# A change to a kernel

A Trainium2 kernel in raw Bass. Each change is traced through the code before it is run; then its result is given, and at the end why.

## The inputs

From the reference program:

~~~python
D_MODEL = 1024
BATCH = 1
SEQ = 512
DEPTH = 2
GRID_W = 64
CTX_LEN = 256
D_MIX = D_MODEL
D_FOURIER = D_MIX // 2
FOURIER_GROUPS = 8
FOURIER_GW = D_FOURIER // FOURIER_GROUPS
D_MLSTM = D_MIX - D_FOURIER
MLSTM_HEADS = 4
MLSTM_HD = D_MLSTM // MLSTM_HEADS
N_GATE = 4 * MLSTM_HEADS
D_IN = D_FOURIER + 2 * D_MLSTM + N_GATE
CONV_K = 3
CHUNK = 128
D_FF = 2816
N_MOD = 9
FFN_RES = 0.5
EPS = 1e-6
kernel_name = "hybrid_fourier_mlstm_macaron_dit"
_drawn_inputs = setup_inputs
def setup_inputs(seed: int = 0) -> dict:
    key = jax.random.key(seed)
    ks = jax.random.split(key, 20)
    nrm = lambda k, shape, s: jax.random.normal(k, shape, jnp.float32) * s
    forget_bias = jnp.linspace(3.0, 6.0, MLSTM_HEADS, dtype=jnp.float32)
    gb = nrm(ks[14], (DEPTH, 4, MLSTM_HEADS), 0.1)
    gb = gb + jnp.stack([jnp.zeros_like(forget_bias), forget_bias,
                         jnp.zeros_like(forget_bias), forget_bias])[None]
    return {
        "x": nrm(ks[0], (BATCH, SEQ, D_MODEL), 1.0),
        "c": nrm(ks[1], (BATCH, D_MODEL), 1.0),
        "ctx": nrm(ks[2], (BATCH, CTX_LEN, D_MODEL), 1.0),
        "c_ctx": nrm(ks[3], (D_MODEL,), 1.0),
        "w_ada": nrm(ks[4], (DEPTH, D_MODEL, N_MOD * D_MODEL), 0.5 * D_MODEL ** -0.5),
        "b_ada": nrm(ks[5], (DEPTH, N_MOD * D_MODEL), 0.02),
        "norm_w": 1.0 + nrm(ks[6], (DEPTH, 6, D_MODEL), 0.05),
        "w_ff_in": nrm(ks[7], (DEPTH, 2, D_MODEL, 2 * D_FF), D_MODEL ** -0.5),
        "w_ff_out": nrm(ks[8], (DEPTH, 2, D_FF, D_MODEL), D_FF ** -0.5),
        "w_in": nrm(ks[9], (DEPTH, D_MODEL, D_IN), D_MODEL ** -0.5),
        "w_fmix": nrm(ks[10], (DEPTH, FOURIER_GROUPS, FOURIER_GW, FOURIER_GW), FOURIER_GW ** -0.5),
        "conv_w": nrm(ks[11], (DEPTH, CONV_K, CONV_K, D_MLSTM), (CONV_K * CONV_K) ** -0.5),
        "conv_b": nrm(ks[12], (DEPTH, D_MLSTM), 0.02),
        "w_qkv": nrm(ks[13], (DEPTH, 3, MLSTM_HEADS, MLSTM_HD, MLSTM_HD), MLSTM_HD ** -0.5),
        "gate_b": gb,
        "mlstm_norm_w": 1.0 + nrm(ks[15], (DEPTH, D_MLSTM), 0.05),
        "w_out": nrm(ks[16], (DEPTH, D_MIX, D_MODEL), D_MIX ** -0.5),
    }
def setup_inputs(seed=0):
    import zlib
    import numpy as np
    out = dict(_drawn_inputs(seed))
    spreads = {}
    factors = {'conv_b': 3.072, 'mlstm_norm_w': 4.469}
    for name, (base, spread) in spreads.items():
        noise = np.random.default_rng([zlib.crc32(name.encode()), seed]).standard_normal(out[name].shape)
        drawn = base * np.exp(spread * noise) if base else spread * noise
        out[name] = __import__('jax').numpy.asarray(drawn.astype(out[name].dtype))
    for name, factor in factors.items():
        out[name] = (out[name] * factor).astype(out[name].dtype)
    return out
~~~

## The kernel

This version passes the check below. Parts that the changes do not touch are left out, as marked.

~~~python
from contextlib import ExitStack, contextmanager
import numpy as np
import concourse.bass as bass
from concourse import mybir
F32 = mybir.dt.float32
F32R = mybir.dt.float32r
BF16 = mybir.dt.bfloat16
ALU = mybir.AluOpType
ACT = mybir.ActivationFunctionType
AX_X = mybir.AxisListType.X
P = 128
D = 1024
KC = D // P
# ... lines 14 to 22 left out
SLOT = 2048
# ... lines 24 to 26 left out
START = 1
# ... lines 28 to 121 left out
def build(nc, x_in, w_ada0, w_ada_t, c_row_in, w_ff_in, w_ff_out, w_in, w_gates, w_out, w_qkv, cvec_in, gate_b_in,
          b_col_in, nw_col_in, nw_out_in, convw_in, convb_in, hn_w_in, fmix_in, dft_l_in, dft_c_in, dft_g_in, tri_in, x_out, gate_out_rows, nm_store, out):
    ctx = ExitStack()
    with ctx:
# ... lines 126 to 146 left out
        w_hi, w_lo = ([w_all[:, i, a, :] for i in range(2)] for a in range(2))
        acc = sb("acc", [P, 2, HB])
        junk = sb("junk", [P, D], BF16)
        silu_row = sb("silu_row", [P, 2, D])
# ... lines 151 to 302 left out
        S = {}
        for name in (
            "c_in silu_one row_spread x_late mod_made mod_act early_consts consts pool_consts ada0_used dve_consts "
            "c_late shift_mm shift_read shift_sb shift_cols scale_one xT_sb first_mod first_act first_hi first_lo "
            "w_raw0 w_raw1 w_hi w_lo w_used "
            "ada_raw ada_used c_row silu_row fin_read gate_cols row_mm gate_sb gate_st silu_c "
# ... lines 309 to 375 left out
        def mixer_act(act, sub, split_w, first_out, late_split, load_constants):
# ... lines 377 to 380 left out
            def evac(ch):
                n = n0 + ch // 2 + (1 if ch >= 4 else 0)
                act.wait_ge(S["w_used"], 2 * n + ch % 2 + 1 + START)
# ... lines 384 to 390 left out
            def conv_silu(h):
                act.wait_ge(S["conv"], 4 * m + h + 1)
                nc.scalar.activation(convT[:, h, :], convT[:, h, :], ACT.Silu).then_inc(S["conv_silu"], 1)
            def split(s):
                split_w(n0 + s, (n0 + s) % 2, KC * 16 if s == 2 else SLOT)
# ... lines 396 to 416 left out
            nc.scalar.activation(g_abs, g_abs, ACT.Exp, scale=-1.0).then_inc(S["g_exp"], 1)
# ... lines 418 to 444 left out
            def take(dst, src, scale, signal):
                nc.scalar.activation(dst, src, ACT.Copy, scale=scale).then_inc(S[signal], 1)
            def project(h, a):
                dst, b0 = ((qT, 2), (kT, 4), (ktok, 2), (vtok, 4))[a]
                act.wait_ge(S["qkv_mm"], 4 * (4 * m + h) + a + 1)
                for g in range(2):
# ... lines 451 to 457 left out
                    ins = nc.scalar.activation(to, src, ACT.Copy, scale=float(HD) ** -0.5 if a in (1, 2) else 1.0)
# ... lines 459 to 502 left out
        def mixer_dve(dve, own, sub, split_w, first_out):
# ... lines 504 to 509 left out
            def split(s):
                split_w(n0 + s, (n0 + s) % 2, KC * 16 if s == 2 else SLOT)
# ... lines 512 to 530 left out
            def gates_copy():
                dve.wait_ge(S["w_used"], 2 * (n0 + 3) + START)
# ... lines 533 to 685 left out
            dve.wait_ge(S["w_used"], 2 * (n0 + 7) + START)
# ... lines 687 to 718 left out
        def mixer_pe(pe, sub, turn_late, banks_free):
# ... lines 720 to 724 left out
            def chunk(ch, groups):
                n = n0 + ch // 2 + (1 if ch >= 4 else 0)
                pe.wait_ge(S["w_lo"], n + 1 + START)
# ... lines 728 to 730 left out
                lo = w_lo[n % 2][:].rearrange("p (k n) -> p k n", k=KC)
# ... lines 732 to 751 left out
            pe.wait_ge(S["w_lo"], n + 1 + START)
            hi = w_hi[n % 2][:, 0:KC * 16].rearrange("p (k j) -> p k j", k=KC)
            lo = w_lo[n % 2][:, 0:KC * 16].rearrange("p (k j) -> p k j", k=KC)
# ... lines 755 to 905 left out
                added(h, 0)
                dft(h)
                added(h, 1)
                maxima(h, 1)
                inter(h, 0)
                intra(h, 0)
                inter(h, 1)
                intra(h, 1)
            pe.wait_ge(S["comb"], 2 * HEADS * (m + 1))
        @block.sync
        def _(sp):
            loop = plain_loop(sp)
            def load(n, par, src, width=SLOT, split=None):
                if not isinstance(n, int) or n >= 2:
                    sp.wait_ge(S["w_lo"], n - 1 + START)
                dst = raw[par][:, 0:width] if split is None else raw[par][:].rearrange("p (c n) -> p c n", c=split)
                sp.dma_start(dst, src).then_inc(S[f"w_raw{par}"], 16)
            def unit(count, half, u):
                l, h = divmod(half, HALVES)
                sp.wait_ge(S["ada_used"], 2 * count + START)
                src = w_ada_t[l].rearrange("(h u) p k -> u p h k", u=4)[u, :, h, :]
                sp.dma_start(acc[:].rearrange("p a n -> p (a n)"), src).then_inc(S["ada_raw"], 16)
            def shift(k):
                sp.dma_start(shift_unit(k), w_ada0[k]).then_inc(S["shift_raw"][k], 16)
            def scale(k):
                sp.dma_start(scale_unit(k), w_ada_t[0, KC + k]).then_inc(S["scale_raw"][k], 16)
            def load_x(tiles, name):
                for t in tiles:
                    sp.dma_start(x[:, t, :], x_in[t]).then_inc(S[name], 16)
            def maxima_rows(sub):
                m = sub["mix"]
                sp.wait_ge(S["nm_hi"], m + 1)
                sp.wait_ge(S["nm_lo"], m + 1)
                sp.dma_start(nm_store.rearrange("a r n -> r a n"), hj_all[0:64, :, 0, 0:P].bitcast(F32)).then_inc(S["nm_st"], 16)
                sp.wait_ge(S["nm_st"], 16 * (m + 1))
                sp.wait_ge(S["w_used"], 2 * (sub["slot"] + 7) + START)
                for a in range(2):
                    rows = nm_store[a].rearrange("(d k h) n -> d h k n", d=2, h=HEADS)
                    for d, k0, k1, t0 in ((0, 2, 6, 0), (0, 0, 2, 4), (1, 0, 6, 0)):
                        src = rows[d, :, k0:k1, :] if d == 0 else rows[d, :, k1 - 1::-1, :]
                        p0 = 8 * a + 4 * d
                        dst = xn_lo[p0:p0 + 4, KC - 1, t0 * P:(t0 + k1 - k0) * P].bitcast(F32).rearrange("p (k n) -> p k n", n=P)
                        sp.dma_start(dst, src).then_inc(S["nm_in"], 16)
            sp.dma_start(cvec[:], cvec_in).then_inc(S["c_in"], 16)
            shift(0)
            sp.dma_start(x[:, 0, :], x_in[0]).then_inc(S["x_first"][0], 16)
            shift(1)
            for t in range(1, GT):
                sp.dma_start(x[:, t, :], x_in[t]).then_inc(S["x_first"][t], 16)
            for dst, src in ((b_col[:], b_col_in), (nw_col[:], nw_col_in)):
                sp.dma_start(dst, src).then_inc(S["early_consts"], 16)
            shift(2)
            shift(3)
# ... lines 959 to 971 stand in the diff
                sp.dma_start(dst, src).then_inc(S["consts"], 16)
            for sub in SUBS:
                l, j, n0 = sub["l"], sub["j"], sub["slot"]
                par0 = n0 % 2
                if sub["kind"] == "ffn":
                    for k in range(LEAD):
                        if n0 + k > 1:
                            load(n0 + k, (par0 + k) % 2, w_ff_in[l, j // 2, k])
                    w = w_ff_out[l, j // 2].rearrange("(s c p) n -> s p c n", c=2, p=P)
                    ahead = range(LEAD, FC + LEAD)
                    load(n0 + LEAD, (par0 + LEAD) % 2, w_ff_in[l, j // 2, 0])
                    for k in ahead:
                        if k + 1 in ahead:
                            load(n0 + k + 1, (par0 + k + 1) % 2, w_ff_in[l, j // 2, k + 1 - LEAD])
                        if k == LEAD and sub["fast"] and sub["st"]:
                            sp.wait_ge(S["xs"], sub["xn"])
                            for t in range(NT):
                                sp.dma_start(x_out[t], x[:, t, :]).then_inc(S["xs_out"], 16)
                        if k == FC + LEAD - 1:
                            load(n0 + sub["in_slots"], (par0 + sub["in_slots"]) % 2, w[0], split=2)
                        if sub["fast"] and k >= 2 * LEAD:
                            for what in sub["units_in"][k - 2 * LEAD]:
                                unit(*what)
                else:
                    src = w_in[l].rearrange("(k p) n -> p k n", p=P)
                    for s in range(7):
                        if s == 2:
                            load(n0 + 2, par0, w_gates[l], KC * 16)
                        else:
                            c0 = (D // 2, 3 * D // 4, 0, 0, D // 4, D, 5 * D // 4)[s]
                            load(n0 + s, (par0 + s) % 2, src[:, :, c0:c0 + 256], split=KC)
                    w = w_out[l].rearrange("(s c p) n -> s p c n", c=2, p=P)
                for g in range(len(sub["groups"])):
                    pb = (n0 + sub["in_slots"] + g * sub["k_slots"]) % 2
                    held = None
                    for s, n, par, what, st in out_steps(sub, g, loop, 0):
                        if sub["kind"] == "mix" or g or not isinstance(s, int) or s:
                            load(n, (pb + par) % 2, w[s], split=2)
                        if sub["fast"] and g == 0 and isinstance(s, int) and s == 1:
                            sp.wait_ge(S["prod"], 6 * ST * (sub["st"] + 1) - 1)
                            if sub["st"]:
                                sp.wait_ge(S["xs_out"], 16 * NT * sub["st"])
                            for t in range(NT):
                                sp.dma_start(x[:, t, :], (x_out if sub["st"] else x_in)[t]).then_inc(S["x_back"], 16)
                        if sub["kind"] == "mix" and g == 0 and s == 1:
                            maxima_rows(sub)
                        if held is not None:
                            unit(*held)
                        held = what
            for p_ in range(NTL):
                sp.wait_ge(S["x_new"], SUBS[-1]["y"] + p_ + 1)
                sp.dma_start(out[p_], x[:, p_, :]).then_inc(S["out_dma"], 16)
            sp.wait_ge(S["out_dma"], 16 * NTL)
        @block.gpsimd
        def _(pool):
# ... lines 1027 to 1082 left out
            def sums(sub, q, par, first=False, second=False):
# ... lines 1084 to 1087 left out
                if second:
                    pool.wait_ge(S["w_used"], 2 * (sub["slot"] + 2 * LEAD) + START)
# ... lines 1090 to 1098 left out
            pool.wait_ge(S["w_lo"], START)
            nc.gpsimd.tensor_tensor(w_lo[0][:, 0:SLOT], raw[0][:], w_hi[0][:, 0:SLOT].bitcast(F32), ALU.subtract).then_inc(S["w_lo"], 1)
# ... lines 1101 to 1116 left out
        def _(act):
            loop = plain_loop(act)
            def split_w(n, par, width=SLOT):
                if isinstance(n, int) and n >= N_SLOTS:
                    return
                act.wait_ge(S[f"w_raw{par}"], n * 8 + (16 - 8 * par))
                if not isinstance(n, int) or n >= 2:
                    act.wait_ge(S["w_used"], n * 2 - 2 + START)
                nc.scalar.activation(w_hi[par][:, 0:width], raw[par][:, 0:width], ACT.Copy).then_inc(S["w_hi"], 1)
            def hj(sub, g, c, hs, b):
# ... lines 1127 to 1133 left out
                act.wait_ge(S["w_used"], hs - 3 + START)
# ... lines 1135 to 1153 left out
            def prenorm_stat(xi, t, i):
                nc.scalar.activation(dummy, x[:, t, :], ACT.Square, scale=1.0 / 32,
# ... lines 1156 to 1158 left out
            def prenorm_scale(xi, t, i):
                act.wait_ge(S["rs2"], xi + 1)
                nc.scalar.activation(ys(i), x[:, t, :], ACT.Copy, scale=stat[:, i, 5:6]).then_inc(S["xs"], 1)
# ... lines 1162 to 1165 left out
            def mean_square(yi, i, src):
                nc.scalar.activation(dummy, src, ACT.Square, scale=1.0 / 32, accum_out=stat[:, i, 0:1]).then_inc(S["y_sq"], 1)
# ... lines 1168 to 1172 left out
            def square_y(sub, g, i):
# ... lines 1174 to 1176 left out
                else:
                    act.wait_ge(S["w_used"], 2 * n_end + START)
# ... lines 1179 to 1186 left out
            def to_mixer(prev, sub):
# ... lines 1188 to 1194 left out
                split_w(n0 + 1, (n0 + 1) % 2)
                late_scale(prev, sub, 1)
                late_split(prev, sub, 0)
                late_stat(prev, sub, 2)
                late_scale(prev, sub, 2)
            def load_constants(sub):
                l, j = sub["l"], sub["j"]
                if sub["kind"] == "mix":
                    act.wait_ge(S["xn_done"], sub["xn"])
                    act.dma_start(qkv_w, w_qkv[l].rearrange("a h d e -> d a h e")).then_inc(S["mix_const"], 16)
                    for dst, src in ((fmix_w, fmix_in[l]), (dft_g, dft_g_in), (tri, tri_in)):
                        act.dma_start(dst, src).then_inc(S["mix_const"], 16)
            def gate_store(sub, b):
                act.wait_ge(S["row_mm"], sub["gate"] + 1)
                if sub["fast"]:
                    act.wait_ge(S["h_done"], sub["proj"] + sub["in_slots"])
                if sub["y"]:
                    act.wait_ge(S["x_new"], sub["y"])
                rows = gate_row[0:2 * KC, 0, 0:P]
                nc.scalar.activation(rows, ps[0:2 * KC, b, 0:P], ACT.Copy).then_inc(S["gate_sb"], 1)
                act.wait_ge(S["gate_sb"], sub["gate"] + 1)
                act.dma_start(gate_out_rows, rows).then_inc(S["gate_st"], 16)
            def gate_load(sub):
                act.wait_ge(S["gate_st"], 16 * (sub["gate"] + 1))
                src = gate_out_rows.rearrange("(k s) p -> s k p", s=2)
                for s in range(2):
                    act.dma_start(gate_row[:, s, :].rearrange("q (k p) -> q k p", p=P), src[s:s + 1].to_broadcast([P, KC, P])).then_inc(S["gate_in"], 16)
            def first_out(sub):
                nb = sub["slot"] + sub["in_slots"]
                for c in range(2):
                    hj(sub, 0, c, 2 * nb + c, nb % 2 * 2 + c)
            act.dma_start(silu_row[0:1, 0], c_row_in[:, 0]).then_inc(S["c_row"], 16)
            act.wait_ge(S["c_in"], 16)
            nc.scalar.activation(silu_c[:], cvec[:], ACT.Silu).then_inc(S["silu_c"], 1)
            act.wait_ge(S["c_row"], 16)
            nc.scalar.activation(silu_row[0:1, 0], silu_row[0:1, 0], ACT.Silu).then_inc(S["silu_one"], 1)
            def turned_copy(t):
                act.wait_ge(S["xT"], t + 1)
                b = first_bank(t)
                nc.scalar.activation(xT_first[:, :, t * P:(t + 1) * P], ps[:, b:b + 2, :].rearrange("p b (c w) -> p (b c) w", w=P),
                                     ACT.Copy).then_inc(S["xT_sb"], 1)
            def first_stat(t):
                act.wait_ge(S["x_first"][t], 16)
                prenorm_stat(t, t, t)
            act.wait_ge(S["row_spread"], 1)
            nc.scalar.activation(silu_row[:, 0, :], psum_tile(1), ACT.Copy).then_inc(S["silu_row"], 1)
            act.wait_ge(S["pool_consts"], 2)
            first_stat(0)
            first_stat(1)
            prenorm_scale(0, 0, 0)
            first_stat(2)
            prenorm_scale(1, 1, 1)
            prenorm_scale(2, 2, 2)
            turned_copy(0)
# ... lines 1249 to 1256 stand in the diff
                part = xT_first[:, k, :]
# ... lines 1258 to 1265 stand in the diff
                    b, col, _, wd = part
                    ins = nc.scalar.activation(gate_out(sub, f, part), ps[:, s * 4 + b, col:col + wd], ACT.Silu)
                ins.then_inc(S["silu"], 1)
            def lead(prev, sub):
                n0, late = sub["slot"], sub["late"]
                par0, x0 = n0 % 2, sub["xn"] - late
                tiles = tiles_of(prev)[1] if prev else list(range(GT, NT))
                def stat_(i):
                    if prev and i < late:
                        act.wait_ge(S["x_new"], sub["y"] - late + i + 1)
                        prenorm_stat(x0 + i, tiles[i], i)
                def scale_(i):
                    if prev and i < late:
                        prenorm_scale(x0 + i, tiles[i], i)
                def split_(i):
                    if i < late:
                        prenorm_split(x0 + i, tiles[i], turn_bank((sub["l"], sub["j"]), i))
                if prev:
                    evacuate(prev, 1)
                split_w(n0 + 1, 1 - par0)
                stat_(0)
                stat_(1)
                scale_(0)
                scale_(1)
                gate_silu(sub, 0, n0, 0, 0, (0,))
                stat_(2)
                scale_(2)
                split_w(n0 + 2, par0)
                split_(0)
                split_(1)
                gate_silu(sub, 1, n0 + 1, 1, 1, (0,))
                split_w(n0 + 3, 1 - par0)
                split_(2)
                gate_silu(sub, 2, n0 + 2, 2, 0, (0,))
                split_w(n0 + 4, par0)
                gate_silu(sub, 3, n0 + 3, 3, 1, (0,))
            def late_turned(sub, i):
                act.wait_ge(S["xT"], GT + i + 1)
                act.wait_ge(S["mod_made"], 1 if i == 0 else 2)
                b = turn_bank((0, 0), i)
                for k in range(KC):
                    part = ps[:, b + k // 4, (k % 4) * P:(k % 4 + 1) * P]
                    s = 0 if i == 0 else 1
                    ins = nc.scalar.activation(part, part, ACT.Identity, scale=m_scale[:, k, s:s + 1], bias=m_shift[:, k, s:s + 1])
                ins.then_inc(S["mod_act"], 1)
                act.wait_ge(S["mod_act"], 1 if i == 0 else 2)
                act.sem_inc(S["modded"], 1)
            def first_lead(sub):
                tile = lambda i: (GT + i, GT + i, turn_bank((0, 0), i))
                act.wait_ge(S["x_late"], 16 * (NT - GT))
                prenorm_stat(GT, GT, GT)
                prenorm_stat(GT + 1, GT + 1, GT + 1)
                prenorm_scale(GT, GT, GT)
                split_w(2, 0)
# ... lines 1320 to 1324 left out
                split_w(3, 1)
# ... lines 1326 to 1329 left out
                split_w(4, 0)
# ... lines 1331 to 1342 left out
            def fast_in(sub):
                n0, st = sub["slot"], ST * sub["st"]
                par0, n1 = n0 % 2, n0 + 2 * LEAD
                for k, n, f, s in tail_steps(sub):
                    if k < 2 * LEAD - 1:
                        split_w(n + 1, (par0 + s + 1) % 2)
                    else:
                        act.wait_ge(S[f"w_raw{par0}"], n1 * 8 + (16 - 8 * par0))
                        act.wait_ge(S["w_used"], 2 * (n1 - 1) + START)
# ... lines 1352 to 1362 left out
                act.wait_ge(S["w_used"], 2 * n1 + START)
# ... lines 1364 to 1367 left out
                for q, s in fast_steps(sub, loop, 0):
# ... lines 1369 to 1386 left out
                    else:
                        split_w(n + 1, par0)
                    act.wait_ge(S["c11"], tq + 1)
                    nc.scalar.activation(fast_tmp(sub, 2 * s), fast_tmp(sub, 2 * s), ACT.Silu).then_inc(S["silu11"], 1)
# ... lines 1391 to 1397 left out
                    nc.scalar.activation(fast_tmp(sub, 2 * s + 1), fast_tmp(sub, 2 * s + 1), ACT.Silu).then_inc(S["silu"], 1)
                    if not last:
                        act.wait_ge(S["w_used"], n * 2 + 2 + START)
                        pair_hi(sub, 3, r)
            prev = None
            for sub in SUBS:
# ... lines 1404 to 1414 left out
                else:
                    to_mixer(prev, sub)
                    mixer_act(act, sub, split_w, first_out, lambda i: late_split(prev, sub, i), load_constants)
                for g in range(len(sub["groups"])):
# ... lines 1419 to 1429 left out
                    for s, n, par, what, st in out_steps(sub, g, loop, 0):
# ... lines 1431 to 1436 left out
                        if sub["kind"] == "ffn" or g or s:
                            split_w(n + 1, ahead)
# ... lines 1439 to 1458 left out
        def _(dve):
            own = Count(dve, S["dve"])
            dve.sem_inc(S["w_lo"], START)
            dve.sem_inc(S["ada_used"], START)
            def split_w(n, par, width=SLOT):
                if isinstance(n, int) and n >= N_SLOTS:
                    return
                dve.wait_ge(S["w_hi"], n + 1)
                if not isinstance(n, int) or n >= 2:
                    dve.wait_ge(S["w_used"], n * 2 - 2 + START)
                nc.vector.tensor_tensor(w_lo[par][:, 0:width], raw[par][:, 0:width], w_hi[par][:, 0:width].bitcast(F32),
                                        ALU.subtract).then_inc(S["w_lo"], 1)
            def hj(sub, g, c, q, hs, b):
# ... lines 1472 to 1474 left out
                dve.wait_ge(S["w_used"], hs - 3 + START)
                nc.vector.tensor_tensor(lo[:, 0:w], hidden(sub, g, c), hi[:, 0:w].bitcast(F32), ALU.subtract).then_inc(S["hj_lo"], 1)
            def unit(count, half, u):
# ... lines 1478 to 1481 left out
                for s in range(n_streams):
                    dve.wait_ge(S["ada_used"], count * 2 + (s + START))
                    ins = nc.vector.scalar_tensor_tensor(out=junk[:], in0=acc[:].rearrange("p a n -> p (a n)"), scalar=1.0,
                                                         in1=silu_row[:, s, :], op0=ALU.mult, op1=ALU.mult,
# ... lines 1486 to 1493 left out
            def finish_units(h, hl, units):
                dve.wait_ge(S["ada_used"], units * 2 + START)
# ... lines 1496 to 1551 left out
            def to_mixer(prev, sub):
# ... lines 1553 to 1559 left out
                split_w(n0 + 1, (n0 + 1) % 2)
# ... lines 1561 to 1563 left out
                prenorm_lo(x0 + 1, tiles[1], bank[1])
                prenorm_mod(x0 + 2, tiles[2], bank[2])
                prenorm_lo(x0 + 2, tiles[2], bank[2])
            def evacuate(sub, g):
                if sub["y"] + g * sub["groups"][0]:
                    dve.wait_ge(S["x_new"], sub["y"] + g * sub["groups"][0])
                if sub["fast"]:
                    dve.wait_ge(S["x_back"], 16 * NT * (sub["st"] + 1))
                dve.wait_ge(S["gate_in"], 32 * (sub["gate"] + 1))
                for i in range(sub["groups"][g]):
                    residual(sub, g, i)
            def first_out(sub):
                nb = sub["slot"] + sub["in_slots"]
                for c in range(2):
                    hj(sub, 0, c, sub["hj"] + c, 2 * nb + c, nb % 2 * 2 + c)
            parts = []
            def scale_part(k, s):
                dve.wait_ge(S["scale_raw"][k], 16)
                if parts:
                    dve.wait_ge(S["ada0_used"], len(parts))
                parts.append((k, s))
                nc.vector.scalar_tensor_tensor(out=junk[:], in0=scale_unit(k), scalar=1.0, in1=silu_row[:, s, :], op0=ALU.mult,
                                               op1=ALU.mult, accum_out=scale_sum[:, k, s:s + 1]).then_inc(S["ada0_used"], 1)
            def first_low(k):
                dve.wait_ge(S["first_hi"], k + 1)
                nc.vector.tensor_tensor(xn_lo[:, k, 0:GW], xT_first[:, k, :], xn_hi[:, k, 0:GW].bitcast(F32), ALU.subtract).then_inc(S["first_lo"], 1)
            turned = set()
            def shift_rows(i):
                dve.wait_ge(S["shift_mm"], 4 * i + 4)
                nc.vector.tensor_copy(shift_sb[:, i, :], ps[0:2, 6 + i, :]).then_inc(S["shift_sb"], 1)
            def shift_cols(i):
                if i in turned:
                    return
                turned.add(i)
                dve.wait_ge(S["shift_cols"], i + 1)
                bias = b_col[:, 4 * i:4 * i + 4].unsqueeze(2).to_broadcast([P, 4, 2])
                nc.vector.tensor_tensor(m_shift[:, 4 * i:4 * i + 4, :], ps[:, 6 + i, 0:8].rearrange("p (c s) -> p c s", s=2), bias,
                                        ALU.add).then_inc(S["shift_read"], 1)
                dve.wait_ge(S["shift_read"], i + 1)
            dve.wait_ge(S["early_consts"], 16 * 2)
            nc.vector.tensor_scalar(scale_bias, b_col[:, KC:2 * KC], 1.0, None, ALU.add).then_inc(S["scale_one"], 1)
            for t in range(GT):
                prenorm_rs(t, t)
            dve.wait_ge(S["silu_row"], 1)
            dve.wait_ge(S["scale_one"], 1)
            shift_rows(0)
            for k in range(KC):
                scale_part(k, 0)
                dve.wait_ge(S["ada0_used"], len(parts))
                own.link(nc.vector.scalar_tensor_tensor(out=scale_col[:, k, 0:1], in0=scale_sum[:, k, 0:1], scalar=scale_bias[:, k:k + 1],
                                                        in1=nw_col[:, 0, 0, k:k + 1], op0=ALU.add, op1=ALU.mult))
                shift_cols(k // 4)
# ... lines 1616 to 1626 stand in the diff
            for name in ("modded", "xn_hi", "xn_done"):
                dve.sem_inc(S[name], GT)
            def gate_mul(sub, k, f, s, groups):
                dve.wait_ge(S["silu"], k + (sub["proj"] + 1))
                for part in in_parts(sub, groups):
                    b, col, _, wd = part
                    hd = gate_out(sub, f, part)
                    ins = nc.vector.tensor_tensor(hd, hd, ps[:, s * 4 + b + 1, col:col + wd], ALU.mult)
                ins.then_inc(S["h_done"], 1)
            def lead(prev, sub):
                n0, late = sub["slot"], sub["late"]
                par0, x0 = n0 % 2, sub["xn"] - late
                tiles = tiles_of(prev)[1] if prev else list(range(GT, NT))
                def rs_(i):
                    if prev and i < late:
                        prenorm_rs(x0 + i, i)
                def mod_(i):
                    if i < late:
                        prenorm_mod(x0 + i, tiles[i], turn_bank((sub["l"], sub["j"]), i))
                def lo_(i):
                    if i < late:
                        prenorm_lo(x0 + i, tiles[i], turn_bank((sub["l"], sub["j"]), i))
                if prev:
                    evacuate(prev, 1)
                split_w(n0 + 1, 1 - par0)
                rs_(0)
                rs_(1)
                mod_(0)
                rs_(2)
                mod_(1)
                gate_mul(sub, 0, 0, 0, (0,))
                split_w(n0 + 2, par0)
                lo_(0)
                lo_(1)
                gate_mul(sub, 1, 1, 1, (0,))
                mod_(2)
                split_w(n0 + 3, 1 - par0)
                lo_(2)
                gate_mul(sub, 2, 2, 0, (0,))
                split_w(n0 + 4, par0)
                gate_mul(sub, 3, 3, 1, (0,))
            def first_lead(sub):
                bank = [turn_bank((0, 0), i) for i in range(GT)]
                scale_part(1, 1)
                prenorm_rs(GT, GT)
                scale_part(2, 1)
                prenorm_rs(GT + 1, GT + 1)
                split_w(2, 0)
                gate_mul(sub, 0, 0, 0, (0,))
                gate_mul(sub, 1, 1, 1, (0,))
                for k in range(3, 5):
                    scale_part(k, 1)
                prenorm_rs(GT + 2, GT + 2)
                for k in range(5, KC):
                    scale_part(k, 1)
                dve.wait_ge(S["ada0_used"], 2 * KC)
                own.link(nc.vector.tensor_tensor(scale_col[:, :, 1], scale_sum[:, :, 1], scale_bias, ALU.add))
                nc.vector.tensor_tensor(m_scale[:, :, 1], scale_col[:, :, 1], nw_col[:, 0, 0, :], ALU.mult).then_inc(S["mod_made"], 1)
                dve.wait_ge(S["mod_made"], 2)
                dve.sem_inc(S["fin_read"], 4)
                split_w(3, 1)
                prenorm_lo(GT, GT, bank[0])
                prenorm_mod(GT + 1, GT + 1, bank[1])
                prenorm_lo(GT + 1, GT + 1, bank[1])
                gate_mul(sub, 2, 2, 0, (0,))
                split_w(4, 0)
                prenorm_lo(GT + 2, GT + 2, bank[2])
                gate_mul(sub, 3, 3, 1, (0,))
                dve.wait_ge(S["consts"], 16 * 6)
                dve.wait_ge(S["pool_consts"], 2)
                nc.vector.tensor_copy(ident_bf[:], ident[:])
                nc.vector.tensor_scalar(mask[:], tri, -1.0, -NEG, ALU.add, ALU.mult).then_inc(S["dve_consts"], 1)
            def t_add(sub, a, out, in0, in1, op):
                if a > 1:
                    dve.wait_ge(S["t_f"], 6 * sub["st"] + a - 1)
                nc.vector.tensor_tensor(t_raw(sub, out), in0, in1, op).then_inc(S["t_f"], 1)
            def t_lo(sub, i, a):
                hi, lo = t_block(sub, i)
                dve.wait_ge(S["t_hi"], 4 * sub["st"] + a)
                nc.vector.tensor_tensor(lo, t_raw(sub, {1: 0, 3: 2, 2: 3, 4: 1}[i]), hi.bitcast(F32), ALU.subtract).then_inc(S["t_lo"], 1)
            def pair_lo(sub, q, i, r, first=False):
                par0, tq = sub["slot"] % 2, q + ST * sub["st"]
                if i == 3:
                    dve.wait_ge(S["w_hi"], q + (sub["slot"] + 2 * LEAD + 1))
                else:
                    dve.wait_ge(S["q_hi"], tq * 3 + (i + 1))
                ins = nc.vector.tensor_tensor(pair_out(par0, i, 1), pair_raw(par0, i, raw[r], first),
                                              pair_out(par0, i, 0).bitcast(F32), ALU.subtract)
                ins.then_inc(S["w_lo" if i == 3 else "q_lo"], 1)
            def fast_in(sub):
                n0, st = sub["slot"], ST * sub["st"]
                par0, n1 = n0 % 2, n0 + 2 * LEAD
                dve.wait_ge(S["xn_done"], sub["xn"])
                for i in range(2):
                    hi, lo = x_block(sub, i, 1)
                    t_add(sub, i + 1, 2 + i, hi.bitcast(F32), lo.bitcast(F32), ALU.add)
                for k, n, f, s in tail_steps(sub):
                    if k < 2 * LEAD - 1:
                        split_w(n + 1, (par0 + s + 1) % 2)
# ... lines 1726 to 1746 left out
                for q in range(ST):
# ... lines 1748 to 1766 left out
                    else:
                        split_w(n + 1, par0)
# ... lines 1769 to 1777 left out
                    dve.wait_ge(S["w_used"], n * 2 + 2 + START)
# ... lines 1779 to 1785 left out
            for sub in SUBS:
# ... lines 1787 to 1796 left out
                else:
                    to_mixer(prev, sub)
                    mixer_dve(dve, own, sub, split_w, first_out)
# ... lines 1800 to 1802 left out
                for g in range(len(sub["groups"])):
# ... lines 1804 to 1814 left out
                    for s, n, par, what, st in out_steps(sub, g, own.loop, 0):
# ... lines 1816 to 1819 left out
                        if sub["kind"] == "ffn" or g or s:
                            split_w(n + 1, ahead)
# ... lines 1822 to 1836 left out
        def _(pe):
            loop = plain_loop(pe)
            mm = nc.tensor.matmul
            pe.sem_inc(S["w_used"], START)
            def project_in(sub, n, par, b, groups=(0, 1)):
                pe.wait_ge(S["w_lo"], n + 1 + START)
                hi = w_hi[par][:].rearrange("p (c k n) -> p k c n", k=KC, c=2)
                lo = w_lo[par][:].rearrange("p (c k n) -> p k c n", k=KC, c=2)
# ... lines 1845 to 1860 left out
            def fast_slot(sub, q, s):
# ... lines 1862 to 1879 left out
                pe.wait_ge(S["w_lo"], n + 1 + START)
# ... lines 1881 to 1883 left out
            def project_out(sub, g, s, n, par, q0, first, last):
                halves = [split_h(sub, 2 * par + c) for c in range(2)]
                hi = w_hi[par][:].rearrange("p (c n) -> p c n", c=2)
                lo = w_lo[par][:].rearrange("p (c n) -> p c n", c=2)
                pe.wait_ge(S["w_lo"], n + 1 + START)
# ... lines 1889 to 1911 left out
                        ins = part(i, c)
                    ins.then_inc(S["w_used"], 1)
            def gate_rows(sub, b):
                pe.wait_ge(S["gate_cols"], sub["gate"] + 1)
                if sub["gate"]:
                    pe.wait_ge(S["gate_sb"], sub["gate"])
                h = 6 * sub["j"] + 4
                nc.tensor.transpose(ps[0:2 * KC, b, 0:P], vecs[:, h:h + 2].rearrange("p a c s -> p (a c s)"), ident[:]).then_inc(S["row_mm"], 1)
            def turn(xi, i, rows, b=6, before=0):
                pe.wait_ge(S["xs"], xi + 1)
                if xi > before:
                    pe.wait_ge(S["xn_done"], xi - before)
                if rows:
                    pe.wait_ge(S["gate_sb"], rows)
                for c in range(KC):
                    ins = nc.tensor.transpose(ps[:, b + c // 4, (c % 4) * P:(c % 4 + 1) * P], ys(i)[:, c * P:(c + 1) * P], ident[:])
                ins.then_inc(S["xT"], 1)
            pe.wait_ge(S["pool_consts"], 2)
            def shift(k):
                pe.wait_ge(S["shift_raw"][k], 16)
                w = shift_unit(k)
                for kc in range(KC):
                    ins = mm(ps[0:2, 6 + k // 4, k % 4 * P:(k % 4 + 1) * P], silu_c[:, kc, :], w[:, kc, :], start=(kc == 0), stop=(kc == KC - 1))
                ins.then_inc(S["shift_mm"], 1)
            def shift_turn(i):
                pe.wait_ge(S["shift_sb"], i + 1)
                for u in range(4):
                    ins = nc.tensor.transpose(ps[:, 6 + i, 2 * u:2 * u + 2], shift_sb[:, i, u * P:(u + 1) * P], ident[0:2, 0:2])
                ins.then_inc(S["shift_cols"], 1)
            def first_part(n, k):
                hi = w_hi[n][:].rearrange("p (c k n) -> p k c n", k=KC, c=2)
                lo = w_lo[n][:].rearrange("p (c k n) -> p k c n", k=KC, c=2)
                pe.wait_ge(S["first_lo"], k + 1)
                if k == 0:
                    pe.wait_ge(S["w_lo"], n + 1 + START)
                for c in range(2):
                    for i, (w, xx) in enumerate(((hi, xn_hi), (hi, xn_lo), (lo, xn_hi))):
                        ins = mm(ps[:, 4 * n + c, 0:GW], w[:, k, c, :], xx[:, k, 0:GW], start=(k == 0 and i == 0), stop=(k == KC - 1 and i == 2),
                                 skip_group_check=True)
                if k == KC - 1:
                    ins.then_inc(S["w_used"], 2)
            pe.wait_ge(S["silu_one"], 1)
            for hf in range(2):
                ins = mm(ps[:, 2 + hf, :], ones[0:1, 0:1].to_broadcast([1, P]), silu_row[0:1, 0, hf * HB:(hf + 1) * HB], start=True, stop=True)
            ins.then_inc(S["row_spread"], 1)
            pe.wait_ge(S["silu_c"], 1)
            shift(0)
            shift(1)
            turn(0, 0, 0, first_bank(0), 0)
            shift(2)
            turn(1, 1, 0, first_bank(1), 1)
            shift(3)
            shift_turn(0)
# ... lines 1965 to 1978 stand in the diff
                     turn_bank((sub["l"], sub["j"]), i), min(i, 1))
            def banks_free(sub, k):
                if sub["y"]:
                    pe.wait_ge(S["gated"], sub["y"] - sub["late"] + min(k, sub["late"]))
            def first_lead(sub):
                turn_late(sub, 0)
                pe.wait_ge(S["h_done"], 1)
                project_in(sub, 2, 0, 0, (0,))
                turn_late(sub, 1)
                turn_late(sub, 2)
                pe.wait_ge(S["h_done"], 2)
                project_in(sub, 3, 1, 1, (0,))
                pe.wait_ge(S["xn_done"], sub["xn"])
            def lead(sub):
                n0, late, p0 = sub["slot"], sub["late"], sub["proj"]
                par0 = n0 % 2
                pe.wait_ge(S["xn_done"], sub["xn"] - late)
                banks_free(sub, 1)
                project_in(sub, n0, par0, 0, (0,))
                turn_late(sub, 0)
                if late > 1:
                    banks_free(sub, 2)
                    turn_late(sub, 1)
                banks_free(sub, late)
                project_in(sub, n0 + 1, 1 - par0, 1, (0,))
                if late > 2:
                    turn_late(sub, 2)
                pe.wait_ge(S["h_done"], p0 + 1)
                project_in(sub, n0 + 2, par0, 0, (0,))
                pe.wait_ge(S["h_done"], p0 + 2)
                project_in(sub, n0 + 3, 1 - par0, 1, (0,))
                pe.wait_ge(S["xn_done"], sub["xn"])
            for sub in SUBS:
                n0 = sub["slot"]
                par0 = n0 % 2
                if sub["kind"] == "ffn":
                    if sub["y"]:
                        lead(sub)
                    else:
                        first_lead(sub)
                    if sub["final"]:
                        gate_rows(sub, 2)
                    for k, n, f, s in tail_steps(sub):
                        pe.wait_ge(S["h_done"], k + (sub["proj"] - 1))
                        project_in(sub, n, (par0 + s) % 2, s, (1,))
                    if sub["final"]:
                        pe.wait_ge(S["gate_sb"], sub["gate"] + 1)
                    for q, s in fast_steps(sub, loop, 0):
                        fast_slot(sub, q, s)
                    pe.wait_ge(S["c11"], ST * (sub["st"] + 1))
                    pe.wait_ge(S["h_done"], sub["proj"] + sub["in_slots"] - (0 if sub["final"] else 1))
                else:
                    mixer_pe(pe, sub, turn_late, banks_free)
# ... lines 2032 to 2056 left out
def kernel(x, c, ctx, c_ctx, w_ada, b_ada, norm_w, w_ff_in, w_ff_out, w_in, w_fmix, conv_w, conv_b, w_qkv, gate_b,
# ... lines 2058 to 2088 left out
    arrays = {
# ... lines 2090 to 2093 left out
        "w_ff_in": np.ascontiguousarray(np.asarray(w_ff_in).reshape(DEPTH, 2, KC, P, 2, FC, P).transpose(0, 1, 5, 3, 4, 2, 6)
# ... lines 2095 to 2124 left out
~~~

## The check

Each version is built for the chip and then run in the instruction-level simulator with its race detector on. The run must end, and the outputs must be finite and agree with the reference within bounds. A version can fail by a data race, a semaphore race, a deadlock, NaN or inf, wrong values, a read of memory that it has not written, or a refusal by the build. The simulator fills memory that was never written with NaN and refuses most reads of bytes that still belong to an earlier tile.

## Change 1, to the kernel above

~~~diff
--- before.py
+++ after.py
@@ -959,13 +959,13 @@
             scale(0)
             load(0, 0, w_ff_in[0, 0, 0])
             scale(1)
+            scale(2)
+            shift(4)
+            load(1, 1, w_ff_in[0, 0, 1])
+            for k in range(5, KC):
+                shift(k)
             sp.dma_start(silu_row[:, 1, :], c_row_in[:, 1, :].to_broadcast([P, D])).then_inc(S["c_late"], 16)
-            scale(2)
-            for k in range(4, KC):
-                shift(k)
-            scale(3)
-            load(1, 1, w_ff_in[0, 0, 1])
-            for k in range(4, KC):
+            for k in range(3, KC):
                 scale(k)
             load_x(range(GT, NT), "x_late")
             for dst, src in ((nw_out[:], nw_out_in), (convw[:], convw_in), (convb[:], convb_in), (hn_w[:], hn_w_in), (tri, tri_in), (gate_b[:], gate_b_in)):
@@ -1249,8 +1249,6 @@
             split_w(0, 0)
             turned_copy(1)
             turned_copy(2)
-            act.wait_ge(S["c_late"], 16)
-            nc.scalar.activation(silu_row[:, 1, :], silu_row[:, 1, :], ACT.Silu).then_inc(S["silu_row"], 1)
             act.wait_ge(S["xT_sb"], GT)
             for k in range(KC):
                 act.wait_ge(S["first_mod"], k + 1)
@@ -1258,8 +1256,11 @@
                 nc.scalar.activation(part, part, ACT.Identity, scale=scale_col[:, k, 0:1], bias=m_shift[:, k, 0:1]).then_inc(S["first_act"], 1)
                 act.wait_ge(S["first_act"], k + 1)
                 nc.scalar.activation(xn_hi[:, k, 0:GW], part, ACT.Copy).then_inc(S["first_hi"], 1)
+                if k == 1:
+                    split_w(1, 1)
                 if k == 2:
-                    split_w(1, 1)
+                    act.wait_ge(S["c_late"], 16)
+                    nc.scalar.activation(silu_row[:, 1, :], silu_row[:, 1, :], ACT.Silu).then_inc(S["silu_row"], 1)
             def gate_silu(sub, k, n, f, s, groups):
                 act.wait_ge(S["w_used"], n * 2 + 2 + START)
                 for part in in_parts(sub, groups):
@@ -1616,11 +1617,12 @@
                 dve.sem_inc(S["first_mod"], 1)
                 if k:
                     first_low(k - 1)
-                if k == 3:
+                if k == 2:
+                    dve.wait_ge(S["w_lo"], 1 + START)
+                    split_w(1, 1)
                     shift_rows(1)
                     dve.wait_ge(S["silu_row"], 2)
                     scale_part(0, 1)
-                    split_w(1, 1)
             first_low(KC - 1)
             nc.vector.tensor_copy(m_scale[:, :, 0:1], scale_col[:, :, 0:1]).then_inc(S["mod_made"], 1)
             dve.wait_ge(S["first_lo"], KC)
@@ -1965,14 +1967,16 @@
             pe.wait_ge(S["xT_sb"], 1)
             turn(2, 2, 0, first_bank(2), 2)
             for k in range(KC):
-                if k < 4:
+                if k < 3:
                     shift(k + 4)
+                else:
+                    first_part(1, k - 3)
                 if k == 3:
                     shift_turn(1)
                 first_part(0, k)
-                if k > 3:
-                    first_part(1, k - 4)
-            for k in range(KC - 4, KC):
+                if k == 2:
+                    shift(7)
+            for k in range(KC - 3, KC):
                 first_part(1, k)
             def turn_late(sub, i):
                 turn(sub["xn"] - sub["late"] + i, i if sub["y"] else GT + i, sub["gate"],
~~~

### Trace

1. Hunks in order.
- Sync queue: `scale(2)`, `shift(4)` and `load(1, 1, ...)` move ahead, then `shift(5..7)`, then the `c_late` DMA into `silu_row[:, 1, :]`, then `scale(3..7)`. Semaphores: `shift_raw`, `scale_raw`, `w_raw1`, `c_late`.
- Scalar, first part: the `c_late` wait and the Silu of `silu_row[:, 1, :]` leave their place after `turned_copy(2)`.
- Scalar, loop: `split_w(1, 1)` moves from k == 2 to k == 1; the Silu pair lands at k == 2. Semaphores: `w_raw1`, `w_hi`, `c_late`, `silu_row`.
- Vector: the block at k == 3 moves to k == 2, gains `dve.wait_ge(S["w_lo"], 1 + START)`, and puts `split_w(1, 1)` before `shift_rows(1)`.
- Tensor: `shift(7)` goes after `first_part(0, 2)`; `first_part(1, k - 3)` starts at k = 3, before `shift_turn(1)` and `first_part(0, k)`; the tail is k = 5..7. PSUM banks 7 (shift), 0/1 and 4/5 (first_part).

2. Sync queue. None of these DMAs has a wait in front: `load` waits only for `n >= 2`, while `shift` and `scale` wait for nothing. Each `shift` and `scale` has its own semaphore by index. `w_raw1` receives its first 16 from this load, and `split_w(1, 1)` waits for 1 * 8 + (16 - 8) = 16, so the count agrees. The DMA skill page says that issue order on a queue is not completion order, and nothing here leans on order. The definitions of `shift_unit` and `scale_unit` are left out, so their bytes cannot be compared with `raw[1]` or `w_lo[1]`.

3. Scalar loop. Does the moved Silu still precede its consumer? It increments `silu_row` to 2, after the first increment from the copy out of `psum_tile(1)`. Vector waits with `dve.wait_ge(S["silu_row"], 2)` before `scale_part(0, 1)`. At k == 2 the Scalar engine has passed `first_mod` >= 3. Vector's increment `dve.sem_inc(S["first_mod"], 1)` in its trip k = 2 stands before the moved block, so that third increment is made before Vector waits for `silu_row`. No cycle arises here.

4. Scalar `split_w(1, 1)` at k == 1. It needs `w_raw1` >= 16, which the DMA supplies; there is no `w_used` wait because n = 1. It raises `w_hi` to 2, after the increment of `split_w(0, 0)`. Vector's `split_w(1, 1)` waits for `w_hi` >= 2 in its trip k = 2. By then `first_mod` is 3 and the Scalar engine can finish k = 1. This closes.

5. Vector `w_lo` wait. START is 1, so the wait asks for 2. Vector itself added START at its beginning, and Pool's subtract on `w_lo[0]` adds 1, following `pool.wait_ge(S["w_lo"], START)`. Pool's preceding lines are left out, but its inputs, `raw[0]` and `w_hi[0]`, come from `split_w(0, 0)`, which the Scalar engine issues before `turned_copy(1)`. The new wait also makes the increments of slot 0 and slot 1 follow one another, so the wait of `first_part(0, 0)` for 2 cannot be met by slot 1.

6. Vector `shift_rows(1)`. It waits: `dve.wait_ge(S["shift_mm"], 4 * i + 4)`, that is 8 for i = 1. Each Tensor `shift(k)` ends with `ins.then_inc(S["shift_mm"], 1)`. So 8 requires all of shift(0) to shift(7). Is shift(7) reachable at the point where Vector now waits?

7. Tensor trips by hand.
- k = 0: shift(4) makes `shift_mm` 5; `first_part(0, 0)` waits `first_lo` >= 1 and `w_lo` >= 2.
- k = 1: shift(5) makes 6; `first_part(0, 1)` waits `first_lo` >= 2.
- k = 2: shift(6) makes 7; `first_part(0, 2)` executes `pe.wait_ge(S["first_lo"], k + 1)`, that is 3. Only after it comes `if k == 2: shift(7)`.
So `shift_mm` reaches 8 only after `first_lo` reaches 3.

8. Vector trips by hand. `first_lo` rises by one per `first_low`.
- k = 0: no `first_low`.
- k = 1: `first_low(0)`, `first_lo` = 1.
- k = 2: `first_low(1)`, `first_lo` = 2; then the moved block: `w_lo` wait, `split_w(1, 1)`, `shift_rows(1)` waiting for `shift_mm` >= 8.
- k = 3: would issue `first_low(2)`, giving 3.
Vector stands in trip 2 for shift(7); Tensor stands in `first_part(0, 2)` for `first_low(2)`, which is behind that Vector wait. Each waits on the other.

9. Could another increment release it? `first_lo` appears with an increment only in `first_low`, all eight calls being on Vector: seven inside the loop and `first_low(KC - 1)` after it, matching `dve.wait_ge(S["first_lo"], KC)`. A ninth increment elsewhere would break that total. `shift_mm` is raised only in `shift`. Both waits block their queue: Vector's sits in its own program order ahead of k = 3, and Tensor's ahead of shift(7). The old order escaped because Vector asked for 8 at k == 3, after `first_low(2)` had given 3, and Tensor issued shift(7) at the head of trip 3, straight after `first_part(0, 2)`. The block moved one trip earlier, but shift(7) stayed behind that same `first_part(0, 2)`.

10. Remaining places. In Tensor trip k = 3, `first_part(1, 0)` waits `first_lo` >= 1 and `w_lo` >= 3, which Vector's early `split_w(1, 1)` would give. The accumulation on banks 4/5 runs k = 0..4 in the loop and 5..7 in the tail, eight parts in order with start at 0 and stop at 7. `shift_turn(1)` waits `shift_sb` >= 2, from `shift_rows(1)`, which never runs. Whether `w_lo[1]` overlaps shift units still unread by Tensor cannot be seen from the printed lines.

11. Weighing. The cycle between `shift_rows(1)` and `first_part(0, 2)` holds on every schedule, since it depends only on queue order and fixed counts. A possible overlap through hidden addresses is unproven. The forecast is that the run stops with Vector waiting on `shift_mm` at 7 of 8 and Tensor waiting on `first_lo` at 2 of 3.

Verdict before the run: it deadlocks (chance of passing: 2 in 100).

### Result

The version deadlocked.

~~~text
DeadlockException: Deadlock detected!
simulate(): machine quiescent with 58 timeline(s) still parked — deadlock:
  core 0 I-1454: parked on SemWait { wait: SyncWait { sync_type: semaphore, id: 118, ant_name: Some("s_first_mod"), wait_mode: sem_ge_imm, wait_value: Some(4), wait_reg: None }, receive_overhead_ns: 8 }
  core 0 I-4057: parked on SemWait { wait: SyncWait { sync_type: semaphore, id: 112, ant_name: Some("s_shift_mm"), wait_mode: sem_ge_imm, wait_value: Some(8), wait_reg: None }, receive_overhead_ns: 7 }
[cut]
~~~

## Trying a fix

Step 8 found this cycle. `s_shift_mm` at 8 is Vector's `shift_rows(1)`; `s_first_mod` at 4 is Scalar's k = 3 wait, stalled behind it. The cut message hides Tensor. The repair must issue `shift(7)` before `first_part(0, 2)`, keeping Vector's earlier block.

~~~diff
--- before.py
+++ after.py
@@ -1970,4 +1970,6 @@
                 if k < 3:
                     shift(k + 4)
+                    if k == 2:
+                        shift(7)
                 else:
                     first_part(1, k - 3)
@@ -1975,6 +1977,4 @@
                     shift_turn(1)
                 first_part(0, k)
-                if k == 2:
-                    shift(7)
             for k in range(KC - 3, KC):
                 first_part(1, k)
~~~

Tensor now needs only `first_lo` at 2 before `shift(7)`, and Vector gives that in `first_low(1)` ahead of its wait for 8. `first_part(1, 0)` then finds `w_lo` at 3 and `shift_turn(1)` finds `shift_sb` at 2; the eight shifts and all totals stay. The remaining risk is storage: `split_w(1, 1)` now precedes `shift_rows(1)` and `scale_part(0, 1)`, and a unit whose address is not printed could share `w_lo[1]`. A pass is more likely. Chance of passing: 82 in 100.

The patched version passed the check.

The run confirms that hoisting `shift(7)` ends the deadlock and that no race or wrong value follows; it was not run on a chip. The patch cures the fault and keeps Vector's early block, but `first_part(0, 2)` now also stands behind `shift(7)`. "The repair must issue" is too strong: `shift_rows(1)` after `first_low(2)` also breaks the cycle. "Needs only `first_lo` at 2" omits `w_lo` at 2 and `shift_raw[7]` at 16.

## Why change 1 failed

The rule, from the code, is that an in-order queue stays at an unmet wait, so an increment queued behind that wait cannot help to release it. Before the change, `first_low(2)` stood ahead of Vector's wait for all eight shifts, and that protected these lines. The Trainium skill's page on debugging hangs lists unsatisfiable semaphore waits as a cause of hangs, so a chip would hang as well (not run).

The trace in hindsight. The decisive work is steps 6 to 8, and it holds.

Step 9 has a faulty argument: "A ninth increment elsewhere would break that total". The wait is `wait_ge` for KC = 8, so nine would still meet it. The printed `first_low` lines alone carry the point, and other lines are left out. Step 5 is wrong on one source: `split_w(0, 0)` writes `w_hi[0]` only, while `raw[0]` is filled by the DMA of `load(0, 0, w_ff_in[0, 0, 0])`; the forecast does not rest on it.

The doubt in steps 2 and 10, overlap of shift or scale units with `raw[1]` or `w_lo[1]`, rested on left-out definitions. The patched version keeps `split_w(1, 1)` ahead of `shift_rows(1)`, and the simulator reported no race and no wrong values.

To carry over. When a wait on a semaphore count moves earlier in one engine's queue, find where the last needed increment is queued on the other engine, and check that nothing ahead of it there waits, directly or through a further engine, for work the moved wait now precedes.
